# A change to a kernel

A Trainium2 kernel in raw Bass. Each change is traced through the code before it is run; then its result is given, and at the end why.

## The inputs

From the reference program:

~~~python
D_MODEL = 1024
BATCH = 1
SEQ = 256
DEPTH = 2
SC_GROUPS = 8
SC_WIDTH = 512
SC_WIDTH_CONV = 3
CF_GROUPS = 8
CF_WIDTH = 512
CF_WIDTH_CONV = 31
EV_IN = 3 * SC_WIDTH + 2 * CF_WIDTH
EV_OUT_IN = SC_WIDTH + CF_WIDTH
LRU_HEADS = 8
LRU_WIDTH = 512
LRU_BLOCK = LRU_WIDTH // LRU_HEADS
LRU_CONV = 4
LRU_C = 8.0
DIL_PATTERNS = ((128, 1), (512, 4), (2048, 16))
N_DIL_GROUPS = len(DIL_PATTERNS)
DIL_HEADS = 4
DIL_HEAD_DIM = 64
DIL_OUT = DIL_HEADS * DIL_HEAD_DIM
DIL_QKV = N_DIL_GROUPS * DIL_OUT
ATTN_BLOCK = 128
OD_IN = 2 * LRU_WIDTH + 3 * DIL_QKV
OD_OUT_IN = LRU_WIDTH + DIL_OUT
D_FF = 2816
FFN_CONV = 3
N_EVEN = (DEPTH + 1) // 2
N_ODD = DEPTH // 2
EPS = 1e-6
N_HEADS = 8
HEAD_DIM = 128
N_KV_HEADS = 2
Q_PER_KV = N_HEADS // N_KV_HEADS
ATTN_WIDTH = N_HEADS * HEAD_DIM
KV_WIDTH = N_KV_HEADS * HEAD_DIM
IDX_HEADS = 8
IDX_DIM = 64
TOPK_MAX = 256
Q_BLOCK = 128
ROPE_THETA = 500000.0
ROPE_FRACTION = 4
SSD_EXPAND = 2
SSD_INNER = SSD_EXPAND * D_MODEL
SSD_GROUPS = 4
def setup_inputs(seed=0):
    out = dict(first_inputs(seed))
    for name, value in second_inputs(seed + 1).items():
        if name != "x":
            out[name + "_2"] = value
    return out
def setup_inputs(seed=0):
    import zlib
    import numpy as np
    out = dict(_drawn_inputs(seed))
    spreads = {}
    factors = {'ev_cf_conv_b': 2.984,
     'ev_cf_ln_b': 5.711,
     'od_lru_ba': 8.0,
     'od_lru_bx': 8.0,
     'od_q_norm_g': 7.817,
     'od_k_norm_g': 8.0,
     'ffn_conv_b': 5.003,
     'norm_mix_w_2': 2.769,
     'ssd_conv_b_2': 7.348,
     'ssd_norm_w_2': 5.156,
     'norm_ffn_w_2': 3.585,
     'ffn_conv_b_2': 7.187,
     'norm_final_w_2': 8.061,
     'ssd_d_2': 4.177}
    for name, (base, spread) in spreads.items():
        noise = np.random.default_rng([zlib.crc32(name.encode()), seed]).standard_normal(out[name].shape)
        drawn = base * np.exp(spread * noise) if base else spread * noise
        out[name] = __import__('jax').numpy.asarray(drawn.astype(out[name].dtype))
    for name, factor in factors.items():
        out[name] = (out[name] * factor).astype(out[name].dtype)
    return out
~~~

## The kernel

This version passes the check below. Parts that the changes do not touch are left out, as marked.

~~~python
from contextlib import ExitStack
import numpy as np
import concourse.bass as bass
from concourse import mybir
F32 = mybir.dt.float32
F32R = mybir.dt.float32r
ALU = mybir.AluOpType
ACT = mybir.ActivationFunctionType
AX_X = mybir.AxisListType.X
P = 128
T = 256
D = 1024
DC = D // P
RING = 4
WSLOTS = 2
KC = 8
# ... lines 17 to 20 left out
NC4 = SC // P
SC_TAPS, CF_TAPS, LRU_TAPS, FFN_TAPS = 3, 31, 4, 3
DIL = ((128, 1), (512, 4), (2048, 16))
DIL_G, DIL_H, DIL_D = 3, 4, 64
DIL_W = DIL_G * DIL_H * DIL_D
FF = 2816
FC = FF // P
DOWN_GROUPS = ((0, 8), (8, 8), (16, 6))
# ... lines 29 to 31 left out
NH, HD, NKV = 8, 128, 2
QPK = NH // NKV
IH, ID = 8, 64
TOPK = min(256, T // 4)
XI = 2048
XCH = XI // P
SH, SG, SN = 32, 4, 128
XBC = XI + 2 * SG * SN
XBC_CH = XBC // P
# ... lines 41 to 77 left out
CCOL, NCONST = columns([
# ... lines 79 to 88 left out
        self.bank, self.slot = first % RING, first % WSLOTS
        self.use = turns + first // RING
# ... lines 91 to 102 left out
    def wait_hi(self, eng, half):
        eng.wait_ge(self.sems.w_hi, 2 * self.number + half + 1)
    def wait_split(self, eng):
        eng.wait_ge(self.sems.w_lo_a, self.number + 1)
        eng.wait_ge(self.sems.w_lo_b, self.number + 1)
    def wait_bank_free(self, eng):
        if not self.fixed or self.number >= RING:
            eng.wait_ge(self.sems.bank_free[self.bank], self.use)
# ... lines 111 to 124 left out
class Chain:
    def __init__(self, eng, sem, base=0):
        self.eng, self.sem, self.base, self.n = eng, sem, base, 0
    def link(self, ins):
        self.n += 1
        ins.then_inc(self.sem, 1)
        self.eng.wait_ge(self.sem, self.base + self.n)
SOFTPLUS_LINKS = 14
LAM_LINKS = SOFTPLUS_LINKS + 2
DT_LINKS = SOFTPLUS_LINKS + 2
IX_LINKS = 2 * (IH + 1 + 2 * (TOPK // 8) + 2)
def build(nc, dram):
    ctx = ExitStack()
    with ctx:
        def sb(name, shape, dtype=F32):
            return ctx.enter_context(nc.sbuf_tensor(name, shape, dtype))
        def psum(name, shape):
            return ctx.enter_context(nc.psum_tensor(name, shape, F32))
# ... lines 143 to 149 stand in the diff
        s.lin_done = sem("lin_done")
        s.norm_sq = sem("norm_sq")
# ... lines 152 to 159 left out
        s.w_hi = sem("w_hi")
# ... lines 161 to 166 left out
        s.y_sc_lo = sem("y_sc_lo")
        s.u_lo = sem("u_lo")
        s.lru_y_hi = sem("lru_y_hi")
        s.lru_y_lo = sem("lru_y_lo")
        s.att_hi = sem("att_hi")
        s.att_lo = sem("att_lo")
# ... lines 173 to 177 left out
        s.merged_lo = sem("merged_lo")
# ... lines 179 to 220 left out
        s.at_pv = sem("at_pv")
        s.at_out = sem("at_out")
        s.rope_rot = sem("rope_rot")
        s.rope_chain = sem("rope_chain")
        s.rope_done = sem("rope_done")
        s.dt_abs = sem("dt_abs")
        s.dt_e = sem("dt_e")
        s.dt_chain = sem("dt_chain")
        s.dt_tr = sem("dt_tr")
        s.dt_tok = sem("dt_tok")
# ... lines 231 to 234 left out
        s.wi_copied = sem("wi_copied")
        s.ix_mm = sem("ix_mm")
        s.ix_rel = sem("ix_rel")
        s.ix_chain = sem("ix_chain")
        s.da_logits = sem("da_logits")
# ... lines 240 to 253 left out
        s.ident_r = sem("ident_r")
        s.ssd_cb = sem("ssd_cb")
# ... lines 256 to 261 stand in the diff
        s.ssd_chain = sem("ssd_chain")
        s.ssd_ydone = sem("ssd_ydone")
# ... lines 264 to 280 left out
        w_hi = [sb(f"w_hi{i}", [P, KC * 256], F32R) for i in range(WSLOTS)]
        w_lo = [sb(f"w_lo{i}", [P, KC * 256], F32R) for i in range(WSLOTS)]
# ... lines 283 to 287 left out
        acc = sb("acc", [P, 2, 2, T])
        sil = std[:, :, T:2 * T]
        score = arena[:, 57 * T:65 * T].rearrange("p (b n) -> p b n", b=2)
        cum_hi = sb("cum_hi", [SH, T], F32R)
# ... lines 292 to 297 stand in the diff
        stat = psum("stat", [P, 2 * T])
        logit = psum("logit", [P, 4, T])
        tr = psum("tr", [P, 2 * T])
        def cut(at, chunks):
            return arena[:, at * T:(at + chunks) * T].rearrange("p (c t) -> p c t", t=T)
# ... lines 303 to 311 left out
        vt = arena[:, 44 * T:50 * T].rearrange("p (t n) -> p t n", t=2)
# ... lines 313 to 317 left out
        xbc = cut(17, XBC_CH)
        zs = cut(41, XCH)
        ix_rel = zs.rearrange("p (b c) t -> p b c t", b=4)
# ... lines 321 to 325 left out
        dtb = cut(71, 3)
# ... lines 327 to 332 left out
        seg = sqf[:, 0:3 * T].rearrange("p (b c) -> p b c", b=2)
        seg_e = sqf[:, 3 * T:6 * T].rearrange("p (b c) -> p b c", b=2)
        y_raw = sq[:, 6:8, :]
        ident = cst[:, CCOL["ident"]:CCOL["ident"] + P]
# ... lines 337 to 342 left out
        def slab_at(stage, n, l=None):
            return Slab(s, AT[stage] + n if l is None else AT2[stage] + l * PER_LAYER + n, 0)
        def slabs(eng, stage, body, l=None, peel=0):
            each_slab(s, eng, slab_at(stage, 0, l).number, COUNT[stage], 0, body, peel)
# ... lines 347 to 352 stand in the diff
            if slab is None:
                return
            slab.wait_hi(eng, half)
            part = slice(half * half_slab, (half + 1) * half_slab)
            eng.tensor_tensor(w_lo[slab.slot][:, part], w_raw[slab.slot][:, part], w_hi[slab.slot][:, part].bitcast(F32),
                              ALU.subtract).then_inc((s.w_lo_a, s.w_lo_b)[half], 1)
        def take_over(eng, stage, l=None):
            eng.wait_ge(s.w_lo_b, slab_at(stage, 0, l).ahead().number)
        def lo_part(eng, lo, whole, hi):
            return eng.tensor_tensor(lo, whole, hi.bitcast(F32), ALU.subtract)
        MERGED = (8, 9, 10, 11, 12, 13, 0, 1)
# ... lines 364 to 371 left out
        def _(sp):
            def stream(stage, l=None):
                width = WIDTH.get(stage, KC * 256)
                def body(slab, n, j):
                    slab.wait_raw_free(sp)
                    at = n if l is None else l * COUNT[stage] + n
# ... lines 378 to 384 stand in the diff
                for stage, _n in SECOND:
                    stream(stage, l)
            for half in range(2):
                sp.wait_ge(s.final, half + 1)
                part = slice(half * DC // 2, (half + 1) * DC // 2)
                sp.dma_start(dram["result"][:, part, :], sq[:, part, :]).then_inc(s.out_written, 16)
            sp.wait_ge(s.out_written, 32)
        @block.gpsimd
        def _(pool):
            def norm_lo(n, chunks, whole):
                for c in chunks:
                    pool.wait_ge(s.h_hi, DC * n + c + 1)
                    pool.wait_ge(s.h_f32, DC * n + c + 1)
# ... lines 398 to 493 left out
        def _(pe):
            def passes(out, lhs, rhs, first, last):
                nc.tensor.matmul(out, lhs[0], rhs[0], start=first, stop=False)
                nc.tensor.matmul(out, lhs[0], rhs[1], start=False, stop=False)
                return nc.tensor.matmul(out, lhs[1], rhs[0], start=False, stop=last)
            def operand(pair, chunks=range(KC)):
                return [(pair[0][:, c, :], pair[1][:, c, :]) for c in chunks]
            h_op = operand((h_hi, h_lo))
            hid = (hid_hi, hid_lo)
            def slab_products(slab, rhs, waits=(None, None)):
                slab.wait_split(pe)
                slab.wait_bank_free(pe)
                wait_chunk, wait_rest = waits
                for half in range(2):
                    out = lin[slab.bank][:, half, :]
                    w = [tuple(part[slab.slot][:, k * 256 + half * P:k * 256 + half * P + P] for part in (w_hi, w_lo))
                         for k in range(len(rhs))]
                    last = len(rhs) - 1
                    if half == 0 and wait_rest is not None:
                        for k, chunk in enumerate(rhs):
                            wait_chunk(k)
                            nc.tensor.matmul(out, w[k][0], chunk[0], start=(k == 0), stop=False)
                            nc.tensor.matmul(out, w[k][1], chunk[0], start=False, stop=False)
                        for k, chunk in enumerate(rhs):
                            wait_rest(k)
                            mm = nc.tensor.matmul(out, w[k][0], chunk[1], start=False, stop=(k == last))
                    else:
                        for k, chunk in enumerate(rhs):
                            if half == 0 and wait_chunk is not None:
                                wait_chunk(k)
                            mm = passes(out, w[k], chunk, k == 0, k == last)
                mm.then_inc(s.lin_done, 1)
            def slab_tokens(slab):
# ... lines 527 to 534 left out
                mm.then_inc(s.lin_done, 1)
            no_waits = (None, None)
            def products(stage, rhs, l=None, waits=no_waits):
                slabs(pe, stage, lambda slab, n, j: slab_products(slab, rhs, waits if isinstance(n, int) and n == 0 else no_waits),
                      l, 0 if waits is no_waits else 1)
            def norm_mean(n):
                for k in (0, 1, 6, 7):
                    if k == 0:
                        pe.wait_ge(s.norm_pre, 2 * n + 2)
                    if k == 6:
# ... lines 545 to 550 stand in the diff
                if n is not None:
                    norm_mean(n)
            def normed(n):
                def wait_hi(k):
                    pe.wait_ge(s.h_hi, DC * n + k + 1)
                def wait_lo(k):
                    half = DC // 2
                    if k < half:
                        pe.wait_ge(s.h_lo_p, half * n + k + 1)
                    else:
                        pe.wait_ge(s.h_lo_v, half * n + k - half + 1)
                return wait_hi, wait_lo
            def ffn(f, n, l=None):
                sfx, base = stage_ffn(f, l)
                ups = 2 + base
                def up(slab, k, j):
# ... lines 567 to 585 stand in the diff
                    c0, chunks = DOWN_GROUPS[g]
                    rhs = operand(hid, [c % HID for c in range(c0, c0 + chunks)])
                    return [slab_at(stage + sfx, at + j, l) for j in range(4)], rhs, \
                        (lambda k: pe.wait_ge(s.hid_split, ups + c0 + k + 1), None)
                slab_list, rhs, waits = group(0, "dnA", 0)
                for j, slab in enumerate(slab_list):
                    slab_products(slab, rhs, waits if j == 0 else no_waits)
                products("upB" + sfx, h_op, l)
                slab_list, rhs, waits = group(1, "dnB", 0)
                for j, slab in enumerate(slab_list):
                    slab_products(slab, rhs, waits if j == 0 else no_waits)
                slab_list, rhs, waits = group(2, "dnB", 4)
                closing(slab_list, rhs, n + 1, waits)
            pe.wait_ge(s.loaded, 32)
            norm_mean(0)
            products("ev_cf", h_op, waits=normed(0))
            products("ev_sc", h_op)
            products("ev_b", h_op)
# ... lines 604 to 609 left out
            pe.wait_ge(s.ln_sq, 1)
            for k in range(NC4):
# ... lines 612 to 620 stand in the diff
                pe.wait_ge(s.qk_sq, n + 1)
                if n >= 1:
# ... lines 623 to 625 left out
            def lru_gate(i):
                for c in range(NC4):
                    mm = nc.tensor.matmul(logit[:, c, :], gate_w[:, i * NC4 + c, :], lru_xc[:, c, :], start=True, stop=True)
# ... lines 629 to 639 left out
            def at_logits(u):
                head, t = u // 2, u % 2
                lo = 64 * (head % 2)
# ... lines 643 to 658 left out
            for u in range(2 * DIL_H):
                head, t = u // 2, u % 2
                lo = 64 * (head % 2)
# ... lines 662 to 667 left out
                for b in range(nb):
                    where = tr[:, b * P:b * P + P] if b < 4 else stat[:, T + (b - 4) * P:T + (b - 3) * P]
                    g, st = b // (t + 1), b % (t + 1)
                    at = g * (t + 1) * P + st * P
                    mm = nc.tensor.transpose(where, score[:, u % 2, at:at + P], ident)
                mm.then_inc(s.at_tr, 1)
                pe.wait_ge(s.at_pt, u + 1)
                if u >= 2:
                    pe.wait_ge(s.at_out, u - 1)
# ... lines 677 to 688 stand in the diff
                def swap(which, n, stage, at=0):
                    r = rope_unit[0]
                    rope_unit[0] += 1
                    slab_at(stage, at, l).wait_released(pe)
                    if r >= 1:
                        pe.wait_ge(s.rope_done, 8 * l + r)
# ... lines 695 to 697 left out
                products("kidtwi", h_op, l, normed(4 + 2 * l))
                def index_products(b):
                    t, half = b // 2, b % 2
                    if b >= 1:
                        pe.wait_ge(s.ix_rel, 4 * l + b)
                    for i in range(4):
                        head = 4 * half + i
                        lo = 64 * (head % 2)
# ... lines 706 to 728 left out
                def da_logits(u):
                    t, kv = u // 2, u % 2
                    n = (t + 1) * P
                    for i in range(QPK):
# ... lines 733 to 749 stand in the diff
                        pe.wait_ge(s.xbc_silu, 12 * (l + 1))
                    else:
                        pe.wait_ge(s.xt_copied, 8 * l + b)
                    for i in range(4):
                        mm = nc.tensor.transpose(stat[:, i * P:i * P + P], xbc[:, 4 * quarter + i, t * P:t * P + P], ident)
                    mm.then_inc(s.xt_tr, 1)
                for u in range(4):
# ... lines 757 to 761 left out
                    if u == 0:
                        pe.wait_ge(s.dt_tok, l + 1)
# ... lines 764 to 767 left out
                    for st in range(t + 1):
                        for i in range(QPK):
                            mm = nc.tensor.transpose((tr, stat)[st][:, i * P:i * P + P],
                                                     da_score[u % 2][:, i, st * P:st * P + P], ident)
                    mm.then_inc(s.da_tr, 1)
                    slab_products(slab_at("z", 2 * u, l), h_op)
                    pe.wait_ge(s.da_pt, 6 * l + (1, 2, 4, 6)[u])
                    for st in range(t + 1):
                        mm = nc.tensor.matmul(tr[:, :], v2[:, st, kv * P:kv * P + P], pt[:, st, 0:4 * P],
                                              start=(st == 0), stop=(st == t))
                    mm.then_inc(s.da_pv, 1)
                    by_token(2 * u)
                    slab_products(slab_at("z", 2 * u + 1, l), h_op)
# ... lines 781 to 793 stand in the diff
                for c in range(XCH):
                    where = (tr, stat)[c % 2]
                    def bank_read():
                        if c >= 2:
                            pe.wait_ge(s.ssd_ydone, XCH * l + c - 1)
                    if c % 4 == 0:
                        g = c // 4
                        bank_read()
                        nc.tensor.matmul(where[:, 0:T], xbc[:, XCH + g, 0:P], xbc[:, XCH + SG + g, :],
# ... lines 803 to 812 left out
                    for head in (2 * c, 2 * c + 1):
                        lo = 64 * (head % 2)
                        pe.wait_ge(s.ssd_m, SH * l + head + 1)
# ... lines 816 to 821 left out
                for g in range(SG):
                    slab_products(slab_at("pa", g, l), operand(hid))
                    pe.wait_ge(s.bn_pre, SG * l + g + 1)
                    for k in range(2):
                        mm = nc.tensor.matmul((tr, stat)[g % 2][:, 0:T], const("mean512"),
                                              sq[:, 4 * (g % 2) + k, :], start=(k == 0), stop=(k == 1))
                    mm.then_inc(s.bn_sum, 1)
                for n in range(8):
# ... lines 830 to 839 stand in the diff
        def _(act):
            def weights_hi(slab):
# ... lines 842 to 844 left out
                for half in range(2):
                    part = slice(half * half_slab, (half + 1) * half_slab)
                    nc.scalar.activation(w_hi[slab.slot][:, part], w_raw[slab.slot][:, part], ACT.Copy).then_inc(s.w_hi, 1)
# ... lines 848 to 850 left out
            def square(j):
                nc.scalar.activation(sq[:, 2 * j:2 * j + 2, :], x[:, 2 * j:2 * j + 2, :], ACT.Square).then_inc(s.norm_sq, 1)
            def root_table():
                nc.scalar.activation(small[:, 63:64], eps[:, :], ACT.Sqrt)
            def norm_root(n):
                act.wait_ge(s.norm_sum, n + 1)
                nc.scalar.activation(std[:, 0, 0:T], stat[:, 0:T], ACT.Sqrt, bias=eps[:, :]).then_inc(s.norm_std, 1)
            def norm(n):
                for c in range(DC):
                    act.wait_ge(s.h_f32, DC * n + c + 1)
# ... lines 861 to 886 left out
            def ffn(f, n, l=None):
                sfx, base = stage_ffn(f, l)
                def up(off):
                    def body(slab, n, j):
# ... lines 891 to 894 left out
                        if l is None:
                            nc.scalar.activation(acc[:, b, 0, :], zz[:, j, 0, :], ACT.Identity,
                                                 bias=pcol(f"fb{f}", c), scale=pcol(f"fw{f}", 2 * FC + c)).then_inc(s.ffn_t0, 1)
                            act.wait_ge(s.ffn_tap, 2 * (base + c) + 2)
                            nc.scalar.activation(sil[:, b, :], acc[:, b, 0, :], ACT.Silu).then_inc(s.ffn_silu, 1)
                        else:
                            for i in range(2):
                                ins = nc.scalar.activation(acc[:, b, i, :], zz[:, j, i, :], ACT.Identity,
                                                           bias=pcol2(l, "fb", i * FC + c),
                                                           scale=pcol2(l, "fw", 2 * 2 * FC + i * FC + c))
                            ins.then_inc(s.ffn2_t0, 1)
                            act.wait_ge(s.ffn2_tap, 4 * (l * FC + c) + 3)
                            nc.scalar.activation(sil[:, b, :], acc[:, b, 0, :], ACT.Silu).then_inc(s.ffn2_silu, 1)
                    return body
                slabs(act, "upA" + sfx, up(0), l)
                straight("dnA" + sfx, lambda slab, k, j: done(slab), l)
                slabs(act, "upB" + sfx, up(UP_A), l)
                residual("dnB" + sfx, n, None, l)
            first, rest = slice(CCOL["mean1024"], CCOL["mean1024"] + P), slice(CCOL["mean1024"] + P, NCONST)
# ... lines 914 to 928 stand in the diff
            norm(0)
            weights_hi(Slab(s, 1, 0))
            def cf_gate(slab, n, j):
                done(slab)
                nc.scalar.activation(sq[:, n, :], lin[slab.bank][:, 1, :], ACT.Sigmoid).then_inc(s.cf_sig, 1)
            slabs(act, "ev_cf", cf_gate)
            def sc_copy(slab, n, j):
                done(slab)
                nc.scalar.activation(sc_c[:, n, :], lin[slab.bank][:, 0, :], ACT.Copy)
                nc.scalar.activation(sc_x[:, n, :], lin[slab.bank][:, 1, :], ACT.Copy).then_inc(s.bank_free[slab.bank], 1)
# ... lines 939 to 947 left out
            nc.scalar.activation(std[:, 0, 0:T], stat[:, T:2 * T], ACT.Sqrt, bias=eps[:, :]).then_inc(s.ln_std, 1)
# ... lines 949 to 951 left out
            for c in range(NC4):
                for out in (sq[:, c, :], hid_hi[:, NC4 + c, :]):
                    ins = nc.scalar.activation(out, diff[:, c, :], ACT.Silu, bias=pcol("ln_b", c), scale=pcol("ln_g", c))
            ins.then_inc(s.u_ready, 1)
# ... lines 956 to 978 left out
            for n in range(COUNT["od_qk"]):
# ... lines 980 to 985 left out
                if n == 4:
# ... lines 987 to 992 left out
                    for func, out in ((ACT.Tanh, lru_th), (ACT.Exp, lru_a)):
                        for c in range(NC4):
                            ins = nc.scalar.activation(out[:, c, :], lru_r[:, c, :], func, scale=small[:, c:c + 1])
                    ins.then_inc(s.lru_a, 1)
# ... lines 997 to 1005 left out
            nc.scalar.activation(lru_th[:, :, :], lru_m[:, :, :], ACT.Sqrt, scale=-1.0).then_inc(s.lru_mult, 1)
            v_copy(2)
            def at_exp(u):
                n = DIL_G * (u % 2 + 1) * P
                act.wait_ge(s.at_max, u + 1)
                nc.scalar.activation(score[:, u % 2, 0:n], score[:, u % 2, 0:n], ACT.Exp,
                                     bias=small[:, 16 + u:17 + u], accum_out=small[:, 24 + u:25 + u]).then_inc(s.at_exp, 1)
            at_exp(0)
            at_exp(1)
            for u in range(2 * DIL_H):
                head, t = u // 2, u % 2
                lo = 64 * (head % 2)
# ... lines 1018 to 1020 left out
                ins = nc.scalar.activation(pt1[u % 2][:, 0:first], tr[:, 0:first], ACT.Copy)
                if n > first:
# ... lines 1023 to 1029 stand in the diff
                if u == 3:
                    act.wait_ge(s.lru_y, 1)
                    nc.scalar.activation(hid_hi[:, 0:NC4, :], lru_hs[:, :, :], ACT.Copy).then_inc(s.lru_y_hi, 1)
            act.wait_ge(s.at_out, 2 * DIL_H)
            nc.scalar.activation(hid_hi[:, NC4:NC4 + 2, :], acc[:, 0, :, :], ACT.Copy).then_inc(s.att_hi, 1)
            residual("od_out", 3, lambda c: pcol("ffn_g1", c))
            ffn(1, 4)
            act.wait_ge(s.loaded_later, 64)
            nc.scalar.activation(ident_r[:, :], ident[0:SH, 0:SH], ACT.Copy).then_inc(s.ident_r, 1)
            def layer(l):
                rope_unit = [0]
                def raw_copy(slab, chunks):
                    r = rope_unit[0]
                    rope_unit[0] += 1
                    if r >= 2:
                        act.wait_ge(s.rope_done, 8 * l + r - 1)
# ... lines 1046 to 1049 left out
                nc.scalar.activation(dscr[0:SH + IH, 2, :], lin[slab.bank][0:SH + IH, 1, :], ACT.Identity,
                                     bias=pcol2(l, "dt_bias")[0:SH + IH, :]).then_inc(s.bank_free[slab.bank], 1)
                nc.scalar.activation(small[0:SH, 40:41], pcol2(l, "a_log")[0:SH, :], ACT.Exp).then_inc(s.a_exp, 1)
                act.wait_ge(s.dt_abs, l + 1)
                nc.scalar.activation(dscr[0:SH, 3, :], dscr[0:SH, 3, :], ACT.Exp, scale=-1.0).then_inc(s.dt_e, 1)
# ... lines 1055 to 1110 left out
                for u in range(4):
                    t = u // 2
                    act.wait_ge(s.da_tr, 4 * l + u + 1)
                    for st in range(t + 1):
                        nc.scalar.activation(pt[:, st, 0:4 * P], (tr, stat)[st][:, :], ACT.Copy).then_inc(s.da_pt, 1)
# ... lines 1116 to 1121 left out
                    nc.scalar.activation(acc[:, u % 2, :, :], tr[:, :], ACT.Copy).then_inc(s.da_out, 1)
# ... lines 1123 to 1125 left out
                def gate_sig(n):
                    act.wait_ge(s.ssd_ydone, XCH * l + 2 * n + 2)
                    slab = slab_at("gates", n, l)
# ... lines 1129 to 1138 stand in the diff
                            gate_sig(n)
                def bn_square(g):
                    nc.scalar.activation(sq[:, 4 * (g % 2):4 * (g % 2) + 4, :], zs[:, 4 * g:4 * g + 4, :], ACT.Square)\
                        .then_inc(s.bn_sq, 1)
                def bn_round(g):
                    act.wait_ge(s.bn_chain, 2 * (SG * l + g) + 2)
                    part = h_hi[:, 4 * g:4 * g + 4, :] if g < 2 else hid_hi[:, 4 * g - 8:4 * g - 4, :]
                    nc.scalar.activation(part, zs[:, 4 * g:4 * g + 4, :], ACT.Copy).then_inc(s.bn_hi, 1)
                act.wait_ge(s.ssd_ydone, XCH * (l + 1))
# ... lines 1148 to 1179 left out
        def _(dve):
# ... lines 1181 to 1238 left out
            def older_taps(outs, ins_, taps, weight, sem, base, release=None):
                k = len(outs)
                for d in range(1, taps):
                    for i in range(k):
                        if d >= 2:
                            dve.wait_ge(sem, base + (d - 2) * k + i + 1)
                        ins = stt(outs[i][:, d:T], ins_[i][:, 0:T - d], weight(taps - 1 - d, i), outs[i][:, d:T],
                                  ALU.mult, ALU.add)
                        last = d == taps - 1 and i == k - 1
                        ins.then_inc(release if last and release is not None else sem, 1)
                return base + (taps - 1) * k
            def ffn(f, l=None):
                sfx, base = stage_ffn(f, l)
                def up(off):
                    def body(slab, n, j):
# ... lines 1254 to 1265 left out
                        else:
# ... lines 1267 to 1272 left out
                            value = acc[:, b, 1, :]
                        dve.wait_ge(s.hid_split, base + c + 1)
                        tt(prod[:, b, :], sil[:, b, :], value, ALU.mult).then_inc(s.ffn_prod, 1)
                    return body
                slabs(dve, "upA" + sfx, up(0), l)
# ... lines 1278 to 1284 stand in the diff
            chain = Chain(dve, s.lam_chain)
            split_lo(dve, Slab(s, 0, 0), 1)
            norm(0, lambda c: pcol("mix_g0", c))
            split_lo(dve, Slab(s, 1, 0), 1)
            def cf_u(n):
                slab = slab_at("ev_cf", n)
                dve.wait_ge(s.cf_sig, n + 1)
                tt(u_pad[:, n, CF_TAPS - 1:], lin[slab.bank][:, 0, :], sq[:, n, :], ALU.mult)\
# ... lines 1293 to 1411 left out
            def layer(l):
# ... lines 1413 to 1499 left out
                def da_probs(u):
# ... lines 1501 to 1503 left out
                    for i in range(QPK):
                        ins = ts(sc4[:, i, :], sc4[:, i, :], small[:, 32 + i:33 + i], None, ALU.mult)
                    ins.then_inc(s.da_p, 1)
# ... lines 1507 to 1523 left out
                assert COUNT["xbc"] > 2 + rounds
                straight("xbc", xbc_taps, l)
                assert ix.n == IX_LINKS
                for u in range(4):
                    if u < 3:
                        da_mask(u + 1)
                    weights(slab_at("z", 2 * u, l))
# ... lines 1531 to 1540 stand in the diff
                                 0.0, ALU.subtract, ALU.min)
                    ins.then_inc(s.ssd_seg, 1)
                def ssd_m(c, j, i):
                    head = 2 * c + i
                    dve.wait_ge(s.ssd_exp, SH * l + head + 1)
                    for t, (lo, n) in enumerate(((0, T), (T, P))):
                        ins = stt(m_buf[:, 2 * (j % 2) + i, lo:lo + n], seg_e[:, i, lo:lo + n],
                                  dt_tok[:, 0, t, bass.ds(head, 1)], cbm[:, lo:lo + n], ALU.mult, ALU.mult)
                    ins.then_inc(s.ssd_m, 1)
                def ssd_out(c, j):
                    dve.wait_ge(s.ssd_y, XCH * l + c + 1)
                    stt(y_raw[:, j % 2, :], xbc[:, c, :], pcol2(l, "ssd_d", c), (tr, stat)[j % 2][:, 0:T],
                        ALU.mult, ALU.add).then_inc(s.ssd_chain, 1)
                    dve.wait_ge(s.ssd_chain, XCH * l + c + 1)
                    tt(zs[:, c, :], y_raw[:, j % 2, :], zs[:, c, :], ALU.mult).then_inc(s.ssd_ydone, 1)
                def ssd_group(g, first):
                    dve.wait_ge(s.ssd_cb, SG * l + g + 1)
                    tt(cbm[:, 0:T], tr[:, 0:T], const("tril", T + P)[:, 0:T], ALU.mult)
                    tt(cbm[:, T:T + P], tr[:, T:T + P], const("tril", T + P)[:, T:], ALU.mult).then_inc(s.ssd_cbm, 1)
# ... lines 1560 to 1567 stand in the diff
                            ssd_out(c - 1, j + 3)
                        if j % 2 == 1:
# ... lines 1570 to 1573 left out
                ssd_out(XCH - 1, 3)
# ... lines 1575 to 1579 left out
                def bn_rest(g):
                    dve.wait_ge(s.bn_hi, SG * l + g + 1)
                    part = (slice(None), slice(4 * (g % 2), 4 * (g % 2) + 4), slice(None))
                    lo, hi = (h_lo, h_hi) if g < 2 else (hid_lo, hid_hi)
                    lo_part(nc.vector, lo[part], zs[:, 4 * g:4 * g + 4, :], hi[part]).then_inc(s.bn_lo, 1)
                for g in range(SG):
# ... lines 1586 to 1589 left out
                    for c in range(4 * g, 4 * g + 4):
                        ins = stt(zs[:, c, :], zs[:, c, :], pcol2(l, "ssd_norm", c), std[:, g % 2, 0:T], ALU.mult, ALU.mult)
                    ins.then_inc(s.bn_chain, 1)
# ... lines 1593 to 1641 left out
        half = rot // 2
# ... lines 1643 to 1658 left out
    after = (k >= q).astype(np.float32)
    put("tril", np.concatenate([after[0:P, :], after[P:, P:]], axis=1))
    return c, dil
def slab_of(w, cols, chunks=None):
# ... lines 1663 to 1674 left out
        part = slab_of(w[c0 * P:(c0 + n) * P], pairs(DC))
# ... lines 1676 to 1683 left out
def kernel(**inputs):
# ... lines 1685 to 1699 left out
        both = np.concatenate([i["ffn_w_gate"][f], i["ffn_w_up"][f]], axis=1)
# ... lines 1701 to 1722 left out
        for part, name in zip(UP_CHUNKS, ("upA", "upB")):
# ... lines 1724 to 1743 left out
        for head in range(8):
# ... lines 1745 to 1749 left out
    dram = {k[3:]: nc.dram_tensor(k, a.shape, F32, kind="ExternalInput").ap() for k, a in arrays.items()}
    dram["result"] = nc.dram_tensor("out_0", (P, DC, T), F32, kind="ExternalOutput").ap()
# ... lines 1752 to 1754 left out
~~~

## The check

Each version is built for the chip and then run in the instruction-level simulator with its race detector on. The run must end, and the outputs must be finite and agree with the reference within bounds. A version can fail by a data race, a semaphore race, a deadlock, NaN or inf, wrong values, a read of memory that it has not written, or a refusal by the build. The simulator fills memory that was never written with NaN and refuses most reads of bytes that still belong to an earlier tile.

## Change 1, to the kernel above

~~~diff
--- before.py
+++ after.py
@@ -143,7 +143,7 @@
         def sem(name):
             return ctx.enter_context(nc.semaphore(name))
         s = Semaphores()
-        s.x_loaded = sem("x_loaded")
+        s.x_loaded = [sem(f"x_loaded{j}") for j in range(4)]
         s.loaded = sem("loaded")
         s.loaded_later = sem("loaded_later")
         s.pads = sem("pads")
@@ -256,6 +256,7 @@
         s.ssd_cbm = sem("ssd_cbm")
         s.ssd_abc = sem("ssd_abc")
         s.ssd_seg = sem("ssd_seg")
+        s.ssd_seg_act = sem("ssd_seg_act")
         s.ssd_exp = sem("ssd_exp")
         s.ssd_m = sem("ssd_m")
         s.ssd_y = sem("ssd_y")
@@ -292,6 +293,7 @@
         cum_lo = sb("cum_lo", [SH, T], F32R)
         ident_r = sb("ident_r", [SH, SH], F32R)
         dt_tok_sb = sb("dt_tok_sb", [P, 4 * SH])
+        dt_tok = dt_tok_sb[:, :].rearrange("p (i t h) -> p i t h", i=2, t=2)
         small = sb("small", [P, 64])
         sqf = sq[:, :, :].rearrange("p c t -> p (c t)")
         lin = [psum(f"lin{i}", [P, 2, T]) for i in range(RING)]
@@ -347,6 +349,7 @@
         def straight(stage, body, l=None):
             for n in range(COUNT[stage]):
                 body(slab_at(stage, n, l), n, n % RING)
+        at_bank = [lin[slab_at("od_out", n).bank] for n in (2, 3)]
         XT_ORDER = ((1, 0), (0, 0), (1, 1), (0, 1), (1, 2), (1, 3), (0, 2), (0, 3))
         half_slab = KC * 256 // 2
         def split_lo(eng, slab, half):
@@ -378,7 +381,8 @@
                     sp.dma_start(w_raw[slab.slot][:, 0:width], dram[stage][at, :, :])\
                         .then_inc(s.w_landed[slab.slot], 16)
                 slabs(sp, stage, body, l)
-            sp.dma_start(x[:, :, :], dram["x"]).then_inc(s.x_loaded, 16)
+            for j in range(4):
+                sp.dma_start(x[:, 2 * j:2 * j + 2, :], dram["x"][:, 2 * j:2 * j + 2, :]).then_inc(s.x_loaded[j], 16)
             for stage, _n in FIRST:
                 stream(stage)
             for l in range(2):
@@ -545,6 +549,25 @@
                         pe.wait_ge(s.norm_sq, 4 * n + 4)
                     mm = nc.tensor.matmul(stat[:, 0:T], const("mean1024"), sq[:, k, :], start=(k == 0), stop=(k == DC - 1))
                 mm.then_inc(s.norm_sum, 1)
+            def late_products(slab_list, rhs, early, wait_chunk):
+                last = len(rhs) - 1
+                for slab in slab_list:
+                    slab.wait_split(pe)
+                    slab.wait_bank_free(pe)
+                    for part in ((range(early),) if len(slab_list) > 1 else (range(early), range(early, last + 1))):
+                        late_part(slab, rhs, part, last, wait_chunk)
+                if len(slab_list) > 1:
+                    for slab in slab_list:
+                        late_part(slab, rhs, range(early, last + 1), last, wait_chunk)
+            def late_part(slab, rhs, chunks, last, wait_chunk):
+                for half in range(2):
+                    for k in chunks:
+                        if half == 0:
+                            wait_chunk(k)
+                        w = tuple(part[slab.slot][:, k * 256 + half * P:k * 256 + half * P + P] for part in (w_hi, w_lo))
+                        mm = passes(lin[slab.bank][:, half, :], w, rhs[k], k == 0 and half == 0, k == last and half == 1)
+                if last in chunks:
+                    mm.then_inc(s.lin_done, 1)
             def closing(slab_list, rhs, n, waits=no_waits):
                 for j, slab in enumerate(slab_list):
                     slab_products(slab, rhs, waits if j == 0 else no_waits)
@@ -567,19 +590,11 @@
                     if not (isinstance(k, int) and k == 0):
                         slab_products(slab, h_op)
                         return
-                    slab.wait_split(pe)
-                    slab.wait_bank_free(pe)
                     wait_hi, wait_lo = normed(n)
-                    for chunks in (range(DC - 2), range(DC - 2, DC)):
-                        for half in range(2):
-                            for c in chunks:
-                                if half == 0:
-                                    wait_hi(c)
-                                    wait_lo(c)
-                                w = tuple(part[slab.slot][:, c * 256 + half * P:c * 256 + half * P + P] for part in (w_hi, w_lo))
-                                mm = passes(lin[slab.bank][:, half, :], w, h_op[c], c == 0 and half == 0,
-                                            c == DC - 1 and half == 1)
-                    mm.then_inc(s.lin_done, 1)
+                    def wait_chunk(c):
+                        wait_hi(c)
+                        wait_lo(c)
+                    late_products([slab], h_op, DC - 2, wait_chunk)
                     norm_mean(n)
                 slabs(pe, "upA" + sfx, up, l, 1)
                 def group(g, stage, at):
@@ -612,9 +627,9 @@
                 mm = nc.tensor.matmul(stat[:, T:2 * T], const("mean512"), sq[:, k, :],
                                       start=(k == 0), stop=(k == NC4 - 1))
             mm.then_inc(s.ln_var, 1)
-            pe.wait_ge(s.y_sc_lo, 1)
-            pe.wait_ge(s.u_lo, 1)
-            closing([slab_at("ev_out", j) for j in range(4)], operand(hid), None)
+            late_products([slab_at("ev_out", j) for j in range(2)], operand(hid), NC4,
+                          lambda k: pe.wait_ge(s.y_sc_lo if k < NC4 else s.u_lo, 1))
+            closing([slab_at("ev_out", j) for j in range(2, 4)], operand(hid), None)
             ffn(0, 1)
             products("od_lru", h_op, waits=normed(2))
             def qk_mean(n):
@@ -677,12 +692,12 @@
                 for b in range(nb):
                     g, st = b // (t + 1), b % (t + 1)
                     v_at = (g * DIL_H + head) * DIL_D
-                    mm = nc.tensor.matmul(lin[u % 2][lo:lo + 64, 0, 0:P], vt[:, st, v_at:v_at + DIL_D],
+                    mm = nc.tensor.matmul(at_bank[u % 2][lo:lo + 64, 0, 0:P], vt[:, st, v_at:v_at + DIL_D],
                                           pt1[u % 2][:, b * P:b * P + P], start=(b == 0), stop=(b == nb - 1))
                 mm.then_inc(s.at_pv, 1)
-            pe.wait_ge(s.lru_y_lo, 1)
-            pe.wait_ge(s.att_lo, 1)
-            closing([slab_at("od_out", j) for j in range(4)], operand(hid, range(6)), None)
+            late_products([slab_at("od_out", j) for j in range(2)], operand(hid, range(6)), NC4,
+                          lambda k: pe.wait_ge(s.lru_y_lo if k < NC4 else s.att_lo, 1))
+            closing([slab_at("od_out", j) for j in range(2, 4)], operand(hid, range(6)), None)
             ffn(1, 3)
             def layer(l):
                 rope_unit = [0]
@@ -733,17 +748,22 @@
                         mm = nc.tensor.matmul(logit[:, i, 0:n], q2[:, kv * QPK + i, t * P:t * P + P],
                                               k2[:, kv, 0:n], start=True, stop=True)
                     mm.then_inc(s.da_logits, 1)
-                pe.wait_ge(s.dt_chain, DT_LINKS * (l + 1))
-                pe.wait_ge(s.wi_copied, l + 1)
-                for i, row in enumerate((0, 2)):
-                    for t in range(2):
-                        mm = nc.tensor.transpose(tr[:, (2 * i + t) * SH:(2 * i + t + 1) * SH],
-                                                 dtb[0:SH, row, t * P:t * P + P], ident[0:SH, 0:SH])
-                mm.then_inc(s.dt_tr, 1)
-                pe.wait_ge(s.rope_done, 8 * l + 8)
-                pe.wait_ge(s.ix_rel, 4 * l + 4)
-                da_logits(0)
-                products("xbc", h_op, l)
+                def dt_by_token():
+                    pe.wait_ge(s.dt_chain, DT_LINKS * (l + 1))
+                    pe.wait_ge(s.wi_copied, l + 1)
+                    for i, row in enumerate((0, 2)):
+                        for t in range(2):
+                            mm = nc.tensor.transpose(tr[:, (2 * i + t) * SH:(2 * i + t + 1) * SH],
+                                                     dtb[0:SH, row, t * P:t * P + P], ident[0:SH, 0:SH])
+                    mm.then_inc(s.dt_tr, 1)
+                def xbc_slab(slab, n, j):
+                    slab_products(slab, h_op)
+                    if isinstance(n, int) and n == 0:
+                        dt_by_token()
+                        pe.wait_ge(s.rope_done, 8 * l + 8)
+                        pe.wait_ge(s.ix_rel, 4 * l + 4)
+                        da_logits(0)
+                slabs(pe, "xbc", xbc_slab, l, 1)
                 def by_token(b):
                     t, quarter = XT_ORDER[b]
                     if b == 0:
@@ -781,13 +801,14 @@
                     by_token(2 * u + 1)
                 def running_sums(c):
                     if c >= 2:
-                        pe.wait_ge(s.ssd_seg, SH * l + 2 * c - 2)
+                        pe.wait_ge(s.ssd_seg_act, XCH * l + c - 1)
                     for i in range(2):
                         head = ident_r[:, 2 * c + i:2 * c + i + 1].to_broadcast([SH, P])
                         out = logit[:, 2 * (c % 2) + i, :]
                         nc.tensor.matmul(out, head, cum_hi[:, :], start=True, stop=False)
                         mm = nc.tensor.matmul(out, head, cum_lo[:, :], start=False, stop=True)
                     mm.then_inc(s.ssd_abc, 1)
+                pe.wait_ge(s.ident_r, 1)
                 pe.wait_ge(s.cum_lo, l + 1)
                 running_sums(0)
                 pe.wait_ge(s.da_out, 4 * l + 4)
@@ -830,10 +851,10 @@
                     slab_products(slab_at("ps", n, l), (h_op, operand(hid))[n // 4],
                                   (lambda k: pe.wait_ge(s.bn_lo, SG * l + 2 * (n // 4) + k // 4 + 1), None)
                                   if n % 4 == 0 else no_waits)
-                closing([slab_at("out", j, l) for j in range(4)], operand(hid, MERGED), None,
-                        (lambda k: pe.wait_ge(s.merged_lo, 4 * l + k // 2 + 1), None))
+                late_products([slab_at("out", 0, l)], operand(hid, MERGED), DC - 2,
+                              lambda k: pe.wait_ge(s.merged_lo, 4 * l + k // 2 + 1))
+                closing([slab_at("out", j, l) for j in range(1, 4)], operand(hid, MERGED), None)
                 ffn(None, 5 + 2 * l, l)
-            pe.wait_ge(s.ident_r, 1)
             for l in range(2):
                 layer(l)
         @block.scalar
@@ -914,15 +935,15 @@
             assert CCOL["mean1024"] == P
             act.dma_start(cst[:, first], dram["consts"][:, first]).then_inc(s.loaded, 16)
             act.dma_start(par[:, :, :], dram["params"].rearrange("p (n a) -> p n a", a=1)).then_inc(s.loaded, 16)
+            act.wait_ge(s.pads, 1)
+            root_table()
+            for j in range(4):
+                act.wait_ge(s.x_loaded[j], 16)
+                square(j)
             act.dma_start(cst[:, rest], dram["consts"][:, rest]).then_inc(s.loaded_later, 16)
             act.dma_start(cst[:, 0:P], dram["consts"][:, 0:P]).then_inc(s.loaded_later, 16)
             act.dma_start(gate_w[:, :, :], dram["gate_w"]).then_inc(s.loaded_later, 16)
             act.dma_start(dil, dram["dil"]).then_inc(s.loaded_later, 16)
-            act.wait_ge(s.pads, 1)
-            act.wait_ge(s.x_loaded, 16)
-            root_table()
-            for j in range(4):
-                square(j)
             act.wait_ge(s.loaded, 32)
             weights_hi(Slab(s, 0, 0))
             norm_root(0)
@@ -1023,7 +1044,7 @@
                     ins = nc.scalar.activation(pt1[u % 2][:, first:n], stat[:, T:T + n - first], ACT.Copy)
                 ins.then_inc(s.at_pt, 1)
                 act.wait_ge(s.at_pv, u + 1)
-                nc.scalar.activation(acc[lo:lo + 64, 0, head // 2, t * P:t * P + P], lin[u % 2][lo:lo + 64, 0, 0:P],
+                nc.scalar.activation(acc[lo:lo + 64, 0, head // 2, t * P:t * P + P], at_bank[u % 2][lo:lo + 64, 0, 0:P],
                                      ACT.Copy).then_inc(s.at_out, 1)
                 if u + 2 < 2 * DIL_H:
                     at_exp(u + 2)
@@ -1129,10 +1150,16 @@
                     nc.scalar.activation(gates[:, n, :, :], lin[slab.bank][:, :, :], ACT.Sigmoid)\
                         .then_inc(s.bank_free[slab.bank], 1)
                 for m in range(XCH // 2):
-                    for head in range(4 * m, 4 * m + 4):
-                        i = head % 2
-                        act.wait_ge(s.ssd_seg, SH * l + head + 1)
-                        nc.scalar.activation(seg_e[:, i, :], seg[:, i, :], ACT.Exp).then_inc(s.ssd_exp, 1)
+                    for c in (2 * m, 2 * m + 1):
+                        act.wait_ge(s.ssd_seg, XCH * l + c + 1)
+                        nc.scalar.activation(seg_e[:, 0, :], seg[:, 0, :], ACT.Exp).then_inc(s.ssd_exp, 1)
+                        act.wait_ge(s.ssd_exp, SH * l + 2 * c)
+                        for t, (lo, n) in enumerate(((0, T), (T, P))):
+                            ins = nc.scalar.activation(seg[:, 1, lo:lo + n], logit[:, 2 * (c % 2) + 1, T - n:T], ACT.Relu,
+                                                       bias=dt_tok[:, 1, t, 2 * c + 1:2 * c + 2], scale=-1.0)
+                        ins.then_inc(s.ssd_seg_act, 1)
+                        act.wait_ge(s.ssd_seg_act, XCH * l + c + 1)
+                        nc.scalar.activation(seg_e[:, 1, :], seg[:, 1, :], ACT.Exp, scale=-1.0).then_inc(s.ssd_exp, 1)
                     done(slab_at("gates", m, l))
                     if m % 2 == 1:
                         for n in range(max(0, m - 2), m):
@@ -1278,7 +1305,8 @@
                 add_residual("dnA" + sfx, l)
                 slabs(dve, "upB" + sfx, up(UP_A), l)
                 add_residual("dnB" + sfx, l)
-            dve.wait_ge(s.x_loaded, 16)
+            for j in range(4):
+                dve.wait_ge(s.x_loaded[j], 16)
             dve.wait_ge(s.loaded, 32)
             dve.wait_ge(s.pads, 1)
             lam = par[:, PCOL["lam"]:PCOL["lam"] + NC4, :].rearrange("p c a -> p (c a)")
@@ -1531,10 +1559,9 @@
                     if u < 3:
                         da_probs(u + 1)
                     weights(slab_at("z", 2 * u + 1, l))
-                dt_tok = dt_tok_sb[:, :].rearrange("p (i t h) -> p i t h", i=2, t=2)
                 dve.wait_ge(s.dt_tok, l + 1)
-                def ssd_seg(c, j, i):
-                    head = 2 * c + i
+                def ssd_seg(c, j):
+                    i, head = 0, 2 * c
                     dve.wait_ge(s.ssd_abc, XCH * l + c + 1)
                     for t, (lo, n) in enumerate(((0, T), (T, P))):
                         ins = ts(seg[:, i, lo:lo + n], logit[:, 2 * (j % 2) + i, T - n:T], dt_tok[:, 1, t, bass.ds(head, 1)],
@@ -1560,8 +1587,7 @@
                     dve.wait_ge(s.ssd_cbm, SG * l + g + 1)
                     for j in range(4):
                         c = 4 * g + j
-                        ssd_seg(c, j, 0)
-                        ssd_seg(c, j, 1)
+                        ssd_seg(c, j)
                         ssd_m(c, j, 0)
                         ssd_m(c, j, 1)
                         if j >= 1 or not first:
~~~

### Trace

1. The hunks.
 - `s.x_loaded` becomes four semaphores. `s.ssd_seg_act` is new. `dt_tok`, a view of `dt_tok_sb`, moves to build scope.
 - `at_bank` names the PSUM banks of `od_out` slabs 2 and 3.
 - SP loads `x` in four DMAs of two chunks each.
 - PE gains `late_products` and `late_part`, and `up` uses them.
 - `ev_out` and `od_out` slabs 0 and 1 go through `late_products`, slabs 2 and 3 through `closing`. PV writes `at_bank`.
 - xbc slab 0 moves ahead of the dt transposes and `da_logits(0)`.
 - `running_sums` waits on `ssd_seg_act`, and the `ident_r` wait moves down.
 - `out` slab 0 is split 6+2 chunks.
 - ACT squares before issuing the later DMAs. The PV copy follows `at_bank`.
 - ACT builds the odd head's `seg`. DVE keeps the even head, and `ssd_seg` counts per c.
 - DVE waits for all four `x_loaded`.

2. x load. Does each reader wait for its bytes? DMA j writes chunks 2j and 2j+1 and adds 16 to its own semaphore. The Trainium skill's DMA page says only the full 16 means landed, and recommends one semaphore per transfer in flight. ACT's `square(j)` reads the same two chunks after `x_loaded[j]` reaches 16, and DVE waits for all four. `root_table()` needs `eps` only, and still follows `pads`. The later DMAs are issued after the squares. The squares need only SP's loads and `pads`, so no cycle forms. Closed.

3. `late_part` flags. With `start` only at k=0, half=0, does half 1 start clean? `lin` is [P,2,T], 2 x 256 x 4 = 2048 bytes, one bank. The PSUM page says a `first_mm` clears the bits of the whole bank, so the first half-1 product overwrites and later ones add. Splitting chunks 0..3 and 4..7 issues no second start. `stop` falls at k=7, half=1 (k=5 for `od_out`). Two interleaved slabs lie in different banks. `lin_done` rises once per slab, slab 0 first, because `last in chunks` holds only for the second part.

4. `late_products` waits. `ev_out` chunks 0..3 wait `y_sc_lo`, chunks 4..7 `u_lo`. `od_out` chunks 0..3 wait `lru_y_lo`, chunks 4 and 5 `att_lo`. `out` chunk k waits `4*l + k//2 + 1`: values 1,1,2,2,3,3 in the first part, then 4,4. Half 1 follows half 0 in each part. Slabs 2 and 3 in `closing` come after every wait was passed. `up` keeps its 6+2 split and both waits.

5. Can PE hang because slab 1 must be split before slab 0 ends? ACT makes slabs 0 and 1 before `ev_cf`, and there are two slots, so slab n+2 is what needs slab n finished. `ev_out` slabs 0 and 1 need only the last two earlier slabs. Neither needs the other's product. The helper bodies are left out, but the printed prologue fits this.

6. `at_bank`. The numbers: ev_cf, ev_sc, ev_b give 10 slabs (2560/256), ev_out 4, ffn 22+12, the odd input projection 13 (3328/256). So `od_out` is 61..64 in banks 1,2,3,0, and `at_bank` is banks 3 and 0. Earlier slabs there are 59 and 60. ACT issues `v_copy(2)` before attention, and PV waits `at_pt`, which ACT raises later. Slabs 61 and 62 use banks 1 and 2, guarded by `wait_bank_free`. Slabs 63 and 64 reuse 3 and 0 after PE passed `att_lo`, which follows `att_hi`, which waits `at_out` 16. Reader and writer use the same index. This also removes a danger: starting slab 61 in bank 1 early would have met the old `lin[1]` copies.

7. xbc move. Does slab 0 need anything that dt transposes or `da_logits(0)` provide? It reads `h_op` and `w`, and writes a `lin` bank. The transposes write `tr`, the logits `logit`, and their waits on `dt_chain`, `wi_copied`, `rope_done` and `ix_rel` go along with them. The peel of 1 makes n an int 0, so the block is emitted once. The ACT and DVE order around `kidtwi` is left out. With two-slab lookahead, xbc 0's weights hang on an already issued slab. Not fully provable, but nothing printed makes a cycle.

8. `ident_r`. It is used in `running_sums`, and the wait stands just before `running_sums(0)`. Plain `ident` in `cst` is used by PE in attention before any layer, so the moved wait is not its first guard. Harmless.

9. Odd head arithmetic. Old: min(L-b,0), then exp. New: Relu(-L+b)=max(b-L,0), then exp with scale -1, the same value. For t=0 it is columns 0:256 from logit 0:256. For t=1 it is `seg` 256:384 from logit 128:256. `seg[:,1]` is 384 wide. The bias is [P,1] at `2c+1`. The ACT page allows a per-partition bias and a PSUM source.

10. Counts. c=0,l=0: DVE raises `ssd_seg` to 1; ACT exps head 0 (`ssd_exp` 1), Relu pair (`ssd_seg_act` 1), waits 1, exps head 1 (`ssd_exp` 2). c=7: waits `ssd_seg` 8, `ssd_exp` 14, `ssd_seg_act` 8. c=15,l=1: waits 32, 62, 32. `ssd_m` waits `32*l+head+1`, at most 64, equal to all increments. Every one has one producer engine.

11. Hazards. ACT overwriting `seg[:,1]`: `ssd_exp` at 2c covers the previous odd exp. DVE overwriting `seg[:,0]`: it passed `ssd_m(c-1,0)`, which waits that exp. ACT overwriting `seg_e`: `ssd_seg` c+1 comes from a DVE instruction behind `ssd_m(c-1,1)`, and the PSUM page calls VectorE's queue strict FIFO. `dt_tok` reaches ACT through DVE's `dt_tok` wait before `ssd_seg`.

12. Bank conflict in `logit`? For c, slots 2*(c%2) and +1 share one 2 KiB bank. DVE reads slot 0; ACT reads slot 1 only after `ssd_seg` c+1, so they are serial. DVE's read for c+1 is the other bank. PE's `running_sums(c)` waits `16*l+c-1`, ACT's read for c-2, which is behind DVE's. For c=2 the value is 1, for c=15 it is 14.

13. New dependence of PE on ACT: could ACT sit in `done` or `gate_sig` while PE needs it? After c=2m+1 ACT waits for gates slab m, then for ydone up to 2m. At that point `ssd_seg_act` is 2m+2, releasing `running_sums(2m+3)`. Outputs up to c=2m-1 need no more. The exact place of the PE gates slab is left out, but that lead suffices for a slab within pair m.

14. Forecast: no fault stands. The riskiest new access is ACT's read of `logit` slot 1 beside DVE and PE in the same bank, closed by `act.wait_ge(s.ssd_seg, XCH * l + c + 1)` and PE's `ssd_seg_act` wait. The residue is the left-out engine orders around xbc and gates.

Verdict before the run: it passes the check (chance of passing: 85 in 100).

### Result

The version passed the check.

## Why change 1 passed

A near version failed with a data race:

~~~text
PsumBankConflict: PSUM bank conflict (core 0): Activation READ(lin1) and the earlier PE WRITE(lin1) both use PSUM bank 1, partitions 64-95, and nothing orders them: the earlier instruction is PE instruction #3028 and engine Activation is only synchronized with PE instructions through #3010.
Prior Instruction I-5984 :  PE Matmult out=[dt.float32@lin1_set+256:[[512, 128], [1, 256]]] in=[dt.float32r@hid_hi_set+256:[[3584, 128], [1, 256]], dt.float32r@w_lo1_set+384:[[2048, 128], [1, 128]]] start_tensor_calc=False stop_tensor_calc=False tile_size=(128, 128) tile_position=(0, 0) 
[cut]
~~~

From that version to this one:

~~~diff
--- before.py
+++ after.py
@@ -350,4 +350,5 @@
             for n in range(COUNT[stage]):
                 body(slab_at(stage, n, l), n, n % RING)
+        at_bank = [lin[slab_at("od_out", n).bank] for n in (2, 3)]
         XT_ORDER = ((1, 0), (0, 0), (1, 1), (0, 1), (1, 2), (1, 3), (0, 2), (0, 3))
         half_slab = KC * 256 // 2
@@ -692,5 +693,5 @@
                     g, st = b // (t + 1), b % (t + 1)
                     v_at = (g * DIL_H + head) * DIL_D
-                    mm = nc.tensor.matmul(lin[u % 2][lo:lo + 64, 0, 0:P], vt[:, st, v_at:v_at + DIL_D],
+                    mm = nc.tensor.matmul(at_bank[u % 2][lo:lo + 64, 0, 0:P], vt[:, st, v_at:v_at + DIL_D],
                                           pt1[u % 2][:, b * P:b * P + P], start=(b == 0), stop=(b == nb - 1))
                 mm.then_inc(s.at_pv, 1)
@@ -1044,5 +1045,5 @@
                 ins.then_inc(s.at_pt, 1)
                 act.wait_ge(s.at_pv, u + 1)
-                nc.scalar.activation(acc[lo:lo + 64, 0, head // 2, t * P:t * P + P], lin[u % 2][lo:lo + 64, 0, 0:P],
+                nc.scalar.activation(acc[lo:lo + 64, 0, head // 2, t * P:t * P + P], at_bank[u % 2][lo:lo + 64, 0, 0:P],
                                      ACT.Copy).then_inc(s.at_out, 1)
                 if u + 2 < 2 * DIL_H:
~~~

The easiest place to break is the early start of `od_out`. `late_products` begins slabs 0 and 1 after `lru_y_lo` alone, while ACT may still be copying attention results out of PSUM. Recounted, 10 + 4 + 34 + 13 = 61 slabs come first, so `od_out` takes numbers 61 to 64 and banks 1, 2, 3, 0.

In the near version the PV products and ACT's copies used `lin[u % 2]`, banks 0 and 1. Its message names a PE write to `lin1` with `w_lo1` and `hid_hi_set+256`. That fits slab 61, chunk 1, half 1, in the early part. ACT read `lin1` with no order after it. `wait_bank_free` does not count these copies.

Here `at_bank = [lin[slab_at("od_out", n).bank] for n in (2, 3)]` gives banks 3 and 0. Slabs 63 and 64 go through `closing`, after `att_lo`. That comes behind `att_hi`, which ACT raises after `act.wait_ge(s.at_out, 2 * DIL_H)`, a count of 8. The kernel before the change used `lin[u % 2]` safely, because PE waited for `att_lo` before any `od_out` product.

The rule is in the message and the PSUM page of the Trainium skill: two engines on one bank and quadrant must be ordered.

On a chip. No chip run of this version is shown, and a pass in the simulator leaves that open.

The trace in hindsight. The forecast was right. Step 6 decided it: it found banks 3 and 0 and named the danger in bank 1 that the near version met. One number there is false: "which follows `att_hi`, which waits `at_out` 16". The wait is `2 * DIL_H`, which is 8. The order it argues still holds.

Steps 5, 7 and 13 rest partly on left-out lines, as does step 6 for the copies of slabs 59 and 60. The pass settles their doubts for the simulator: no deadlock around xbc or gates, and no conflict in banks 3 and 0.

To carry over. When a product is moved ahead of a wait, list every other user of its PSUM bank, since that wait may have protected them too. Check especially users that the bank's own free count does not cover.
